# A change to a kernel

A Trainium2 kernel in Tile. Each change is traced through the code before it is run; then its result is given, and at the end why.

## The inputs

From the reference program:

~~~python
D_MODEL = 1024
BATCH = 1
SEQ = 256
DEPTH = 1
N_META = 16
ATTN_HEADS = 4
ATTN_HEAD_DIM = 64
ATTN_VALUE_DIM = 2 * ATTN_HEAD_DIM
ATTN_WIDTH = ATTN_HEADS * ATTN_VALUE_DIM
CONV_WIDTH = D_MODEL - ATTN_WIDTH
CONV_K = 3
MIX_WIDTH = ATTN_WIDTH + CONV_WIDTH
IN_PROJ_WIDTH = 3 * ATTN_WIDTH + 3 * CONV_WIDTH
N_EXPERTS = 16
EC_CAPACITY_FACTOR = 2
D_FF_EXPERT = 2 * D_MODEL
ROPE_THETA = 10000.0
Q_BLOCK = 128
NORM_EPS = 1e-6
N_BRANCHES = 4
BRANCH_WIDTH = 512
D_FF = 4 * D_MODEL
DN_HEADS = 4
DN_HEAD_DIM = 128
DN_CONV = 4
DN_CHUNK = 64
MLA_HEADS = 4
MLA_Q_RANK = 256
MLA_KV_RANK = 128
MLA_NOPE = 128
MLA_ROPE = 64
MLA_V = 128
MLA_QK_DIM = MLA_NOPE + MLA_ROPE
SG_GROUPS = 4
SG_GROUP_DIM = 128
SG_CHUNK = 128
FOX_HEADS = 4
FOX_HEAD_DIM = 128
D_IN = sum(IN_SPLITS)
_drawn_inputs = setup_inputs
def setup_inputs(seed=0):
    out = dict(first_inputs(seed))
    for name, value in second_inputs(seed + 1).items():
        if name != "x":
            out[name + "_2"] = value
    return out
def setup_inputs(seed=0):
    import zlib
    import numpy as np
    out = dict(_drawn_inputs(seed))
    spreads = {}
    factors = {'lambda_q1': 8.0,
     'attn_subln_g': 3.729,
     'ffn_norm_g': 3.964,
     'mla_q_norm_g_2': 6.351,
     'mla_kv_norm_g_2': 3.432,
     'mla_qk_q_g_2': 6.075,
     'mla_qk_k_g_2': 6.016,
     'fox_q_norm_g_2': 4.181,
     'fox_k_norm_g_2': 4.613,
     'dn_out_norm_g_2': 3.466,
     'sg_v_norm_g_2': 4.938,
     'sg_b_s_2': 3.411}
    for name, (base, spread) in spreads.items():
        noise = np.random.default_rng([zlib.crc32(name.encode()), seed]).standard_normal(out[name].shape)
        drawn = base * np.exp(spread * noise) if base else spread * noise
        out[name] = __import__('jax').numpy.asarray(drawn.astype(out[name].dtype))
    for name, factor in factors.items():
        out[name] = (out[name] * factor).astype(out[name].dtype)
    return out
~~~

## The kernel

This version passes the check below. Parts that the changes do not touch are left out, as marked.

~~~python
from contextlib import ExitStack, nullcontext
import numpy as np
import concourse.bass as bass
import concourse.tile as tile
from concourse import mybir
F32 = mybir.dt.float32
F32R = mybir.dt.float32r
BF = mybir.dt.bfloat16
I32 = mybir.dt.int32
AF = mybir.ActivationFunctionType
ALU = mybir.AluOpType
AX = mybir.AxisListType
PSUM = bass.MemoryType.PSUM
EPS = 1e-6
NE = 16
CAP = 34
L1 = 272
TT = ((128, 16), (128, 144), (16, 0))
MR = 48
CONST = {}
def _consts():
    f = np.float32
    out, at = [], 0
    def put(name, a):
        nonlocal at
        a = np.asarray(a, f)
        full = np.zeros((128, a.shape[1]), f)
        full[: a.shape[0]] = a
        CONST[name] = (at, a.shape[1], a.shape[0])
        out.append(full)
        at += a.shape[1]
    i = np.arange(128)
    put("ident", np.eye(128))
    rot = np.zeros((128, 128))
    for b in range(0, 128, 64):
        for j in range(32):
            rot[b + 32 + j, b + j] = -1.0
            rot[b + j, b + 32 + j] = 1.0
    put("rot", rot)
# ... lines 40 to 44 left out
    put("tri", (i[:, None] <= i[None, :]))
    put("ones", np.ones((128, 128)))
    put("iota", np.broadcast_to(np.arange(1, CAP + 1, dtype=f), (128, CAP)))
    return np.concatenate(out, axis=1)
CONSTS1 = _consts()
class Ctx:
    holds = []
def persistent(g, ctx):
    tc, nc = g.tc, g.nc
    g.slots, g.nchunk = [], -1
    g.ws, g.nsplit = [], -1
    g.cst = ctx.enter_context(tc.tile_pool(name="cst", bufs=1))
    g.ident = g.cst.tile([128, 128], F32, name="ident")
# ... lines 58 to 64 left out
def load_ident(g):
    at, n, _ = CONST["ident"]
    g.nc.scalar.dma_start(g.ident, g.I["consts"][:, at : at + n])
def load_const(g, pool, name, tag=None, eng=None):
    at, n, rows = CONST[name]
    t = pool.tile([rows, n], F32, tag=tag or "c_" + name, name="c_" + name)
    (eng or g.nc.sync).dma_start(t, g.I["consts"][:rows, at : at + n])
    return t
class Split:
    def __init__(self, tiles, per, cols):
        self.tiles, self.per, self.cols = tiles, per, cols
    def __getitem__(self, ix):
        p, k = ix[0], ix[1]
        if self.cols:
            lo = ix[2].start
            i = lo // self.per
            return self.tiles[i][p, k, lo - i * self.per : ix[2].stop - i * self.per]
        return self.tiles[k // self.per][(p, k % self.per) + tuple(ix[2:])]
def load(g, src, a, b, loads=1):
    nc = g.nc
    g.nchunk += 1
    pool = g.slots[g.nchunk % len(g.slots)]
    r = pool.tile([128, 2048], F32, tag="raw", name="raw")
    rv = r[:, : a * b].rearrange("p (a b) -> p a b", a=a)
    for i in range(loads):
        ks = slice(i * a // loads, (i + 1) * a // loads)
        nc.sync.dma_start(rv[:, ks], src[:, ks])
    return rv
def chunk(g, src, a, b, cols=False, loads=1):
    nc = g.nc
    rv = load(g, src, a, b, loads)
    if cols:
        n, per = 2, b // 2
        xs = [rv[:, :, i * per : i * per + per] for i in range(2)]
    else:
# ... lines 100 to 123 stand in the diff
    r = pool.tile([128, n], F32, tag=tag, name="rs_r")
    ins = nc.vector.tensor_scalar(t[:rows], ss[:rows], 1.0 / width, EPS, op0=ALU.mult, op1=ALU.add)
    nc.gpsimd.tensor_tensor(r[:rows], t[:rows], g.nhalf[:rows, :n], op=ALU.pow)
    return (r, ins) if first else r
def keep_warm(g, n, ins, p):
    z = g.ident.bitcast(BF)
    with g.tc.issue_after(ins.ins):
        for _ in range(n):
            g.nc.tensor.matmul(p[:, :256], z[:, 0:128], z, start=True, stop=True)
def block1(g):
    tc, nc, I = g.tc, g.nc, g.I
    lam_init = 0.8 - 0.6
    tw = dict(reuse_waits="tile")
    p1 = g.cl.enter_context(tc.tile_pool(name="p1", bufs=1))
    cM = ExitStack()
    w = cM.enter_context(tc.tile_pool(name="w_1", bufs=2, side="right"))
    g.ws, g.nsplit = [w], -1
    px = cM.enter_context(tc.tile_pool(name="px", bufs=1, side="right"))
    x2 = p1.tile([MR, 1024], F32, name="x2")
    xin = [g.h[:, 0], g.h[:, 1], x2]
    vec = p1.tile([128, 21], F32, name="vec")
    cw, fg = vec[:, 0:12].rearrange("p (j k) -> p j k", j=3), vec[:, 12:20]
    convh = px.tile([128, 4, L1], F32R, name="convh")
    convl = px.tile([128, 4, L1], F32R, name="convl")
    hT = px.tile([128, 8, L1], F32, name="hT")
    qT = px.tile([128, 4, L1], F32, tag="qT", name="qT")
    kT = px.tile([128, 4, L1], F32, tag="kT", name="kT")
    with ExitStack() as cA:
        sm = cA.enter_context(tc.tile_pool(name="sm1", bufs=4))
        pA = cA.enter_context(tc.tile_pool(name="pA", bufs=1))
        wA = cA.enter_context(tc.tile_pool(name="wA", bufs=2))
        w3 = cA.enter_context(tc.tile_pool(name="w3", bufs=2))
        ps = cA.enter_context(tc.tile_pool(name="psA", bufs=2, space=PSUM))
        pt = cA.enter_context(tc.tile_pool(name="psT", bufs=2, space=PSUM))
        pz = cA.enter_context(tc.tile_pool(name="psZ", bufs=1, space=PSUM))
        pa = cA.enter_context(tc.tile_pool(name="psO", bufs=2, space=PSUM))
# ... lines 160 to 172 stand in the diff
        nlam = pA.tile([128, 1], F32, name="nlam")
        xh = pA.tile([128, 8, L1], F32R, name="xh")
        xl = pA.tile([128, 8, L1], F32R, name="xl")
        mg = p1.tile([128, 8], F32, name="mg")
        vr = pA.tile([21, 128], F32, name="vr")
        vv = pA.tile([128, 3, 4, 128], F32, name="vv")
        ucv = pA.tile([128, 4, L1 + 2], F32, name="ucv")
        osb = [pA.tile([128, 4, 128], F32, name=f"osb{i}") for i in range(2)]
        osm = pA.tile([128, 128], F32, name="osm")
        R = pA.tile([128, L1], F32, name="R")
        R2 = pA.tile([128, L1], F32, name="R2")
        ones = pA.tile([128, 128], F32, name="ones1")
        zero = wA.tile([128, 128], F32, tag="aT", name="zero")
        nc.vector.memset(zero, 0.0)
        nc.gpsimd.memset(ones, 1.0)
# ... lines 188 to 233 stand in the diff
                    nc.vector.tensor_scalar(
                        dg[i][:rows, :rows], g.ident[:rows, :rows], r[:rows, i : i + 1], None, op0=ALU.mult
                    )
            with tc.issue_after(mm.ins):
                for i, (rows, col) in enumerate(TT):
                    nc.tensor.matmul(p[:, col : col + rows], ones[:rows], dg[i][:rows, :rows], start=True, stop=True)
            nc.vector.tensor_copy(R, p[:, :L1])
            for t in (cos, sin):
                nc.gpsimd.tensor_tensor(t, t, R, op=ALU.mult)
            nc.gpsimd.tensor_tensor(R2, R, R, op=ALU.mult)
            return r
        def rope(dst, p, scale):
            s = w3.tile([128, L1], F32, tag="rs_s", name="rope_s")
            nc.scalar.activation(s, p[:, :L1], AF.Copy, scale=scale)
            rp = pt.tile([128, 512], F32, tag="pt", name="rope_r")
            nc.tensor.matmul(rp[:, :L1], rot, s, start=True, stop=True)
# ... lines 250 to 253 left out
        def softmax_T(s, rows):
# ... lines 255 to 258 left out
            for j in range(2):
                nc.scalar.activation(
                    e[:rows, j], s[:rows, j, :L1], AF.Exp, bias=nm[:rows, j : j + 1], accum_out=sums[:rows, j : j + 1]
# ... lines 262 to 270 left out
            p = pa.tile([128, 512], F32, tag="pt", name="aT_p")
            for kt, (kr, kc) in enumerate(TT):
                nc.tensor.transpose(p[:kr, kt * 128 : kt * 128 + rows], a1[:rows, kc : kc + kr], g.ident[:rows, :rows])
# ... lines 274 to 278 left out
        def attend(h):
            for i, (rows, col) in enumerate(TT[:2]):
                s = pz.tile([128, 2, 512], F32, tag="pz", name="scores")
                for j in range(2):
                    nc.tensor.matmul(
                        s[:rows, j, :L1],
                        qT[64 * j : 64 * j + 64, h, col : col + rows],
                        kT[64 * j : 64 * j + 64, h, :],
# ... lines 287 to 290 left out
                o = pa.tile([128, 512], F32, tag="pt", name="o_p")
                for kt, (kr, kc) in enumerate(TT):
# ... lines 293 to 295 left out
                nc.scalar.activation(osb[i][:, h], o[:rows, :128], AF.Copy)
        def attend_meta():
            s = pz.tile([128, 2, 512], F32, tag="pz", name="scores")
            nc.vector.memset(s[:, :, :L1], 0.0)
            for h in range(4):
                for j in range(2):
                    nc.tensor.matmul(
                        s[32 * h : 32 * h + 16, j, :L1],
                        qT[64 * j : 64 * j + 64, h, 0:16],
                        kT[64 * j : 64 * j + 64, h, :],
# ... lines 306 to 309 left out
            o = pa.tile([128, 512], F32, tag="pt", name="o_p")
            nc.vector.memset(o[:, :128], 0.0)
            for kt, (kr, kc) in enumerate(TT):
# ... lines 313 to 317 left out
            nc.scalar.activation(osm, o[:, :128], AF.Copy)
        def subln(src, n, col, rows):
            sq = wA.tile([128, 4, 128], F32, tag="e", name="osq")[:, :n]
            nc.gpsimd.tensor_tensor(sq, src, src, op=ALU.mult)
            ss = sm.tile([128, 4], F32, tag="oss", name="oss")
            nc.vector.tensor_reduce(ss[:, :n], sq, axis=AX.X, op=ALU.add)
            r = rstd(g, sm, ss[:, :n], 128, n, 128, tag=f"ors{n}")
            nc.vector.tensor_tensor(
                sq, src, r.rearrange("p (h o) -> p h o", o=1).to_broadcast([128, n, 128]), op=ALU.mult
            )
            p = pt.tile([128, 512], F32, tag="pt", name="mixT_p")
            for h in range(n):
                nc.tensor.transpose(p[:, h * 128 : h * 128 + 128], sq[:, h], g.ident)
            pv = p[:, : n * 128].rearrange("p (h t) -> p h t", h=4)[:, :, :rows]
            mh = atth[:, :, col : col + rows]
            nc.scalar.activation(mh, pv, AF.Copy, scale=sub8)
            nc.vector.scalar_tensor_tensor(
                attl[:, :, col : col + rows], pv, sub8, mh.bitcast(F32), op0=ALU.mult, op1=ALU.subtract
            )
        def vblock(b, p):
            s = w3.tile([128, L1], F32, tag="rs_s", name="v_s")
            nc.scalar.activation(s, p[:, :L1], AF.Copy)
            q = pt.tile([128, 512], F32, tag="pt", name="v_p")
            for i, (rows, col) in enumerate(TT):
                nc.tensor.transpose(q[:rows, i * 128 : i * 128 + 128], s[:, col : col + rows], g.ident)
            nc.vector.tensor_tensor(
                vv[:, 0:2, b],
                q[:, 0:256].rearrange("p (a b) -> p a b", a=2),
                r[:, 0:2].rearrange("p (h o) -> p h o", o=1).to_broadcast([128, 2, 128]),
# ... lines 347 to 360 stand in the diff
            nc.vector.tensor_copy(vec, p[:, 0:21])
            nc.vector.tensor_scalar(sub8, vec[:, 20:21], 1.0 - lam_init, None, op0=ALU.mult)
            lp = wA.tile([128, 2, 64], F32, tag="e", name="lp")
            nc.vector.tensor_tensor(lp, lamv[:, 0::2], lamv[:, 1::2], op=ALU.mult)
            ls = pA.tile([128, 2], F32, name="ls")
            nc.vector.tensor_reduce(ls, lp, axis=AX.X, op=ALU.add)
            le = pA.tile([128, 2], F32, name="le")
            nc.scalar.activation(le, ls, AF.Exp)
            nc.vector.tensor_tensor(nlam, le[:, 1:2], le[:, 0:1], op=ALU.subtract)
            nc.vector.tensor_scalar(nlam, nlam, -lam_init, None, op0=ALU.add)
        lamv = pA.tile([128, 4, 64], F32, name="lamv")
        kinds = {"q": 0, "k": 512, "v": 1024, "x": 1536, "b": 2048, "c": 2560}
# ... lines 373 to 402 stand in the diff
                    rope(kT[:, b], p, 1.0)
                elif kd == "v":
                    vblock(b, p)
# ... lines 406 to 411 stand in the diff
                    u = ucv[:, b, 1 : L1 + 1]
                    nc.vector.tensor_tensor(u, p[:, :L1], u, op=ALU.mult)
                    nc.gpsimd.tensor_tensor(u, u, R2, op=ALU.mult)
                else:
                    t = w3.tile([128, L1], F32, tag="rs_s", name="cv")
                    nc.scalar.activation(t, ucv[:, b, 0:L1], AF.Copy, scale=cw[:, 0, b : b + 1])
                    for tap in (1, 2):
                        nc.vector.scalar_tensor_tensor(
                            t, ucv[:, b, tap : tap + L1], cw[:, tap, b : b + 1], t, op0=ALU.mult, op1=ALU.add
                        )
                    nc.gpsimd.tensor_tensor(t, t, R, op=ALU.mult)
# ... lines 423 to 433 stand in the diff
    g.Sg = rx.tile([128, 2, 8, 64], F32, name="Sg")
    nc.gpsimd.memset(g.xg, 0.0)
    nc.gpsimd.memset(g.Sg, 0.0)
    g.S = rx.tile([128, 2, 8, CAP], F32R, name="S")
    g.Sm = rx.tile([MR, 8, CAP], F32R, name="Sm")
    g.pos = rx.tile([128, 3, NE], F32, tag="pos", name="pos")
    g.aff = aff = rx.tile([128, 3, NE], F32, tag="aff", name="aff")
    with ExitStack() as c1:
        pB = c1.enter_context(tc.tile_pool(name="pB", bufs=1, **tw))
        po = c1.enter_context(tc.tile_pool(name="psO", bufs=2, space=PSUM, **tw))
        pt = c1.enter_context(tc.tile_pool(name="psR", bufs=4, space=PSUM, **tw))
# ... lines 445 to 447 left out
        nc.vector.tensor_tensor(gw, gw, fg.rearrange("p (k o) -> p k o", o=1).to_broadcast([128, 8, NE]), op=ALU.mult)
        tri = pB.tile([128, 128], BF, name="tri")
        trim = pB.tile([16, MR], BF, name="trim")
        one = pB.tile([128, 128], BF, name="one")
        nc.vector.tensor_copy(tri, trif)
        nc.vector.memset(trim, 0.0)
        nc.vector.tensor_copy(trim[:, 0:16], trif[:16, :16])
        nc.vector.tensor_copy(trim[:, 32:48], trif[:16, :16])
        nc.vector.memset(one, 1.0)
        four = pB.tile([128, NE], F32, name="four")
        nc.vector.tensor_tensor(four, g.ident[:, 0:NE], g.ident[:, 32 : 32 + NE], op=ALU.add)
        for a in (64, 96):
            nc.vector.tensor_tensor(four, four, g.ident[:, a : a + NE], op=ALU.add)
# ... lines 461 to 466 left out
        sqj = pB.tile([128, 256], BF, name="sqj")
        def logits(ds):
            ins = None
            for d in ds[::-1]:
                c = 32 * (d % 4)
                with tc.issue_after(ins.ins) if ins else nullcontext():
                    i = nc.tensor.matmul(lgT[c : c + NE, :L1], gw[:, d], hT[:, d], start=(d < 4), stop=(d > 3))
                ins = ins or i
        for c in range(4):
            cs = slice(c * 256, c * 256 + 256)
            wh, wl = chunk(g, I["w_out"][0][:, cs].rearrange("(k p) f -> p k f", p=128), 8, 256, cols=True)
            for j in range(2):
                d = 2 * c + j
                js = slice(j * 128, j * 128 + 128)
                o = po.tile([128, 512], F32, tag="po", name="wo_p")
                for n, k in enumerate((4, 5, 6, 7, 0, 1, 2, 3)):
                    mh, ml = (atth, attl) if k < 4 else (convh, convl)
                    nc.tensor.matmul(o[:, :L1], wh[:, k, js], mh[:, k % 4], start=(n == 0), stop=False)
                    nc.tensor.matmul(o[:, :L1], wh[:, k, js], ml[:, k % 4], start=False, stop=False)
                    nc.tensor.matmul(o[:, :L1], wl[:, k, js], mh[:, k % 4], start=False, stop=(n == 7))
                nc.vector.tensor_tensor(hT[:, d], o[:, :L1], hT[:, d], op=ALU.add)
            if c:
                logits(((0, 1, 2, 3), (4, 5), (6, 7))[c - 1])
            p = pt.tile([128, 512], F32, tag="pt", name="h_p")
            pm = pt.tile([128, 512], F32, tag="pt", name="hm_p")
            for j in range(2):
                d = 2 * c + j
                hm3 = pB.tile([128, MR], F32, tag="hm3", bufs=2, name="hm3")
                nc.gpsimd.tensor_copy(hm3.rearrange("p (o t) -> p o t", o=3), mb(hT[:, d, 0:16], 3))
                for i, (rows, col) in enumerate(TT[:2]):
                    u = p[:, i * 256 + j * 128 : i * 256 + j * 128 + 128]
                    nc.tensor.transpose(u, hT[:, d, col : col + rows], g.ident)
                nc.tensor.transpose(pm[:MR, j * 128 : j * 128 + 128], hm3, g.ident)
# ... lines 500 to 502 left out
            for i in range(3):
                rows, src = (MR, pm[:MR, :256]) if i == 2 else (128, p[:, i * 256 : i * 256 + 256])
                last = nc.scalar.activation(sqj[:rows], src, AF.Square, accum_out=ss[:rows, i, c : c + 1])
            if c < 3:
                nc.vector.tensor_copy(g.h[:, :, cs], p.rearrange("p (t f) -> p t f", t=2))
                nc.vector.tensor_copy(x2[:, cs], pm[:MR, :256])
        for i, (rows, col) in enumerate(TT):
            ins = nc.tensor.matmul(tok[:rows, i], lgs[:, col : col + rows], four, start=True, stop=True)
        warm(g.W[0], ins)
        cM.close()
        if g.dbg and "h1" in g.dbg:
            nc.sync.dma_start(g.dbg["h1"][0:16], x2[0:16])
# ... lines 515 to 526 left out
        r, ins = rstd(g, pB, ss3, 128, 3, 1024, tag="r3", first=True)
        nc.vector.tensor_reduce(nb, tok, axis=AX.X, op=ALU.max)
        nc.vector.tensor_tensor(z, tok, b3(nb), op=ALU.subtract)
        ins = nc.vector.tensor_tensor(z, z, b3(r), op=ALU.mult)
        with tc.issue_after(ins.ins):
            nc.vector.tensor_copy(g.h[:, :, cs], p.rearrange("p (t f) -> p t f", t=2))
        ins = nc.scalar.activation(aff, z, AF.Exp)
        with tc.issue_after(ins.ins):
            nc.scalar.activation(x2[:, cs], pm[:MR, :256], AF.Copy)
# ... lines 536 to 539 left out
        affT_p = pt.tile([128, 512], F32, tag="pt", name="affT_p")
        for i, (rows, col) in enumerate(TT):
            ins = nc.tensor.transpose(affT_p[:NE, col : col + rows], aff[:rows, i], g.ident[:rows, :rows])
        warm(g.W[1], ins)
        affT = pB.tile([NE, L1], F32, name="affT")
        sel = pB.tile([NE, L1], F32, name="sel")
        selm = pB.tile([NE, MR], F32, name="selm")
        m8 = pB.tile([NE, 8], F32, name="m8")
        for n in range(5):
            src = affT if n else affT_p[:NE, :L1]
            nc.vector.max(m8, src)
# ... lines 551 to 560 stand in the diff
            if i == 2:
                src, rows = selm, MR
            nc.tensor.transpose(p[:rows, i * NE : i * NE + NE], src, g.ident[:NE, :NE])
        st3 = pB.tile([128, 3, NE], BF, name="selT")
        nc.vector.tensor_copy(st3[:MR, 2], p[:MR, 2 * NE : 3 * NE])
        nc.vector.tensor_copy(st3[:, 0:2], p[:, : 2 * NE].rearrange("p (t e) -> p t e", t=2))
        pp = pt.tile([128, 512], F32, tag="pt", name="pos_p")
        nc.tensor.matmul(pp[:MR, 2 * NE : 3 * NE], trim, st3[:16, 2], start=True, stop=True)
        for i in range(2):
# ... lines 570 to 573 left out
            ins = nc.tensor.matmul(o, tri, st3[:, i], start=False, stop=True)
        warm(g.W[2], ins)
        ins = nc.vector.tensor_tensor(
            g.pos[:, 0:2], pp[:, : 2 * NE].rearrange("p (t e) -> p t e", t=2), st3[:, 0:2], op=ALU.mult
        )
        with tc.issue_after(ins.ins):
            nc.vector.tensor_tensor(g.pos[:MR, 2], pp[:MR, 2 * NE : 3 * NE], st3[:MR, 2], op=ALU.mult)
        g.hh, g.hl = [], []
        ph = c1.enter_context(tc.tile_pool(name="hs", bufs=2, side="right", **tw))
        for i in range(2):
            a = rt.tile([128, 1024], F32R, tag=f"hh{i}", name=f"hh{i}")
            b = rt.tile([128, 1024], F32R, tag=f"hl{i}", name=f"hl{i}")
            hs = ph.tile([128, 1024], F32, tag="hs", name="hs")
            with tc.issue_after(late):
                nc.scalar.activation(a, g.h[:, i], AF.Copy, scale=r[:, i : i + 1])
            with tc.issue_after(late):
                nc.scalar.activation(hs, g.h[:, i], AF.Copy, scale=r[:, i : i + 1])
            nc.gpsimd.tensor_tensor(b, hs, a.bitcast(F32), op=ALU.subtract)
            g.hh.append(a)
            g.hl.append(b)
        g.hm = rt.tile([MR, 1024], F32R, tag="hm", name="hm")
        ml = slice(32, 48)
        with tc.issue_after(late):
            nc.scalar.activation(g.hm, x2, AF.Copy, scale=r[:MR, 2:3])
        with tc.issue_after(late):
            nc.scalar.activation(x2[ml], x2[ml], AF.Copy, scale=r[ml, 2:3])
        nc.gpsimd.tensor_tensor(g.hm[ml], x2[ml], g.hm[ml].bitcast(F32), op=ALU.subtract)
def places(g, hf):
    nc = g.nc
    es = slice(hf * 8, hf * 8 + 8)
    io = g.iota.rearrange("p (o c) -> p o c", o=1)
    ps = g.pos[:, :, es].rearrange("p t (e o) -> p t e o", o=1)
    for i in range(3):
        rows = MR if i == 2 else 128
        nc.vector.tensor_tensor(
            g.Sm if i == 2 else g.S[:, i],
            io[:rows].to_broadcast([rows, 8, CAP]),
            ps[:rows, i].to_broadcast([rows, 8, CAP]),
            op=ALU.is_equal,
        )
def weigh(g, hf):
    es = slice(hf * 8, hf * 8 + 8)
    for i in range(2):
        ins = g.nc.gpsimd.tensor_tensor(
            g.Sg[:, i, :, 0:CAP],
            g.S[:, i].bitcast(F32),
            g.aff[:, i, es].rearrange("p (e o) -> p e o", o=1).to_broadcast([128, 8, CAP]),
# ... lines 621 to 623 left out
def gather(g, ps):
    nc = g.nc
    parts = [(h[i], g.S[:, i]) for i in range(2) for h in (g.hh, g.hl)] + [(g.hm, g.Sm)]
    for k in range(8):
        p = ps.tile([128, 512], F32, tag="mt", name="gat_p")
        o = p[:, : 8 * CAP]
        for n, (h, S) in enumerate(parts):
# ... lines 631 to 634 left out
        xg = g.xg[:, k, :, 0:CAP]
        if k % 2:
            nc.scalar.activation(xg, pv, AF.Copy, scale=g.fg[:, k : k + 1])
        else:
            nc.vector.tensor_scalar(xg, pv, g.fg[:, k : k + 1], None, op0=ALU.mult)
def moe(g, pc):
    tc, nc, I = g.tc, g.nc, g.I
    HALF = (slice(0, 64), slice(64, 128))
    with ExitStack() as c:
        wk = c.enter_context(tc.tile_pool(name="wkm", bufs=2))
        ps = c.enter_context(tc.tile_pool(name="psm", bufs=2, space=PSUM))
        def pair(p, x, w, first, last):
            for n in range(2):
                nc.tensor.matmul(p[HALF[n]], x, w[:, n * 512 : n * 512 + 512], start=first, stop=last)
        for e in range(g.NEXP):
            if e == 0:
                places(g, 0)
                gather(g, ps)
                last = weigh(g, 0)
            if e == min(8, g.NEXP - 1):
                with tc.issue_after(last.ins):
                    q2 = params2(g, pc)
            if e == min(10, g.NEXP - 1):
                with tc.issue_after(g.last.ins), tc.issue_after(g.lastv.ins):
                    params2_calc(g, q2, *(ps.tile([128, 512], F32, tag="mt", name="ws_p") for _ in range(2)))
            sT_p = ps.tile([128, 512], F32, tag="mt", name="sT_p")
            for i in range(2):
                for n in range(2):
                    nc.tensor.matmul(
                        sT_p[HALF[n], i * 128 : i * 128 + 128], g.Sg[:, i, e % 8], g.ident, start=True, stop=True
# ... lines 665 to 667 left out
            hT = wk.tile([128, 16, 64], F32, tag="hT", bufs=1, name="hT")
            for fh in range(2):
                for nm, weights in (("g", I["w_gate"]), ("u", I["w_up"])):
                    p = ps.tile([128, 512], F32, tag="p" + nm, bufs=1, name="p" + nm)
                    for kq in range(4):
                        w = load(
# ... lines 674 to 688 left out
                    pt = ps.tile([128, 512], F32, tag="mt", name="gT_p")
                    for j in range(4):
                        js = slice(j * 128, j * 128 + 128)
                        nc.tensor.transpose(pt[:, js], s[:, js], g.ident)
                    if nm == "g":
                        sl = wk.tile([128, 512], F32, tag="sl", name="sl")
                        nc.scalar.activation(sl, pt, AF.Silu)
                    else:
                        h = hT[:, fh * 8 : fh * 8 + 8].rearrange("p (n j) c -> p j n c", n=2)
                        pv, sv = (x.rearrange("p (j n c) -> p j n c", j=4, n=2) for x in (pt, sl))
                        nc.vector.tensor_tensor(h, sv, pv, op=ALU.mult)
            if e == 7:
                places(g, 1)
                gather(g, ps)
                last = weigh(g, 1)
            py = ps.tile([128, 512], F32, tag="py", bufs=2, name="py")
            for q in range(8):
                w = load(g, I["w_down"][0, e, q * 256 : (q + 1) * 256].rearrange("(k p) f -> p k f", p=128), 2, 1024)
                for kk in range(2):
                    K = q * 2 + kk
                    pair(py, hT[:, K], w[:, kk], K == 0, K == 15)
            ys = wk.tile([128, 512], F32, tag="s", name="ys")
            g.last = nc.scalar.activation(ys, py, AF.Copy)
            for i in range(2):
                pn = [ps.tile([128, 512], F32, tag="mt", name="cmb_p") for _ in range(2)]
# ... lines 714 to 722 left out
def _consts2():
    f = np.float32
    out, at = [], 0
    def put(name, a):
        nonlocal at
        a = np.asarray(a, f)
        CONST[name] = (at + CONSTS1.shape[1], a.shape[1], 128)
        out.append(np.broadcast_to(a, (128, a.shape[1])))
        at += a.shape[1]
# ... lines 732 to 747 left out
def params2(g, pool):
    nc, I = g.nc, g.I
    q = Ctx()
    dma = nc.sync.dma_start
    def row(name, src, n):
        t = pool.tile([128, n], F32, name="r_" + name)
        dma(t, src.broadcast_to([128, n]))
        return t
    q.inv = load_const(g, pool, "inv")
    q.tri0 = load_const(g, g.rt, "tri", tag="hh1")
    q.rows = g.rt.tile([98, 128], F32, tag="hl0", name="p_rows")
# ... lines 759 to 761 left out
    def vec(src):
        n = src.shape[0]
        dma(q.rows[q.n : q.n + n], src)
# ... lines 765 to 791 left out
    q.half = pool.tile([128, 2, 128], F32, name="half")
# ... lines 793 to 797 left out
def params2_calc(g, q, pw, pw2):
# ... lines 799 to 801 left out
    nc.tensor.transpose(pw[:, 0:98], q.rows, g.ident[:98, :98])
# ... lines 803 to 805 left out
    for gi in range(4):
        nc.tensor.transpose(pw2[:, gi * 128 : gi * 128 + 128], q.sgw[:, gi], g.ident)
    nc.vector.tensor_tensor(q.wsT, v4(pw2), mb(q.tri0), op=ALU.mult)
    nc.gpsimd.memset(q.half, 0.0)
    for c in range(2):
        nc.gpsimd.memset(q.half[64 * c : 64 * c + 64, c], 1.0)
# ... lines 812 to 820 left out
    c3 = float(np.float32(rest - c2))
    for c in (c1, c2, c3):
# ... lines 823 to 829 left out
def hb(ap, n=4):
    rows = ap.shape[0]
    return ap.rearrange("p (h o) -> p h o", o=1).to_broadcast([rows, n, 128])
def mb(ap, n=4):
    rows, c = ap.shape
    return ap.rearrange("p (o c) -> p o c", o=1).to_broadcast([rows, n, c])
def v4(ap, n=4):
    return ap.rearrange("p (h c) -> p h c", h=n)
BANK = dict(pj="pj", ml="pj", tr="pt", dl="pd", sg="pt", at="pa", ao="pa")
BANK["as"] = "pa"
BANKS = dict(pj=3, pt=2, pd=1, pa=2)
# ... lines 841 to 844 left out
def block2(g, q):
    tc, nc, I = g.tc, g.nc, g.I
    TS = [slice(0, 128), slice(128, 256)]
# ... lines 848 to 851 left out
    with ExitStack() as c0:
        sm = c0.enter_context(tc.tile_pool(name="sm2", bufs=3, **tw))
        raw_pool(g, c0, "raw_2", g.RAW2, side="right", **tw)
        g.ws, g.nsplit = [c0.enter_context(tc.tile_pool(name="w_2", bufs=4, side="right", **tw))], -1
# ... lines 856 to 858 left out
        px = c1.enter_context(tc.tile_pool(name="px2", bufs=1, **tw))
        cP = ExitStack()
        pq = {tag: cP.enter_context(tc.tile_pool(name=tag + "2", bufs=n, space=PSUM)) for tag, n in BANKS.items()}
        def bank(role, name):
            tag = BANK[role]
            return pq[tag].tile([128, 512], F32, tag=tag, name=name)
        xh = px.tile([128, 8, 256], F32R, name="x2h")
        xl = px.tile([128, 8, 256], F32R, name="x2l")
        def to_T(hn, gain, xh, xl, ptp):
            done = []
            for k in range(8):
                p = ptp("nT_p")
                for t in range(2):
                    nc.tensor.transpose(p[:, TS[t]], hn[t][:, k * 128 : (k + 1) * 128], g.ident)
# ... lines 873 to 882 left out
        for n in range(2):
            ns = slice(n * 512, n * 512 + 512)
            for t in range(2):
                z = tn.tile([128, 512], BF, tag="z", name="f_z")
                e = nc.vector if n and t else nc.gpsimd
                hold1 = e.tensor_tensor(ys[t][:, ns], g.h[:, t, ns], fg[:, ns], op=ALU.mult)
# ... lines 889 to 895 left out
        hold2 = nc.vector.scalar_tensor_tensor(ms[:, 1], ms[:, 0], EPS, ms[:, 1], op0=ALU.mult, op1=ALU.add)
# ... lines 897 to 907 left out
        hv = {"1": hold1, "2": hold2, "3": hold4, "0": None}
        ha = {"1": getattr(g, "last", None), "2": hold3, "0": None}
        g.holds = [(ha[x], hv[y], nc.vector) for x, y in zip(*str(g.NH).split("9"))]
        to_T(hn, q.n1, xh, xl, lambda nm: bank("tr", nm))
        cN.close()
        W = I["w_in_2"][0]
# ... lines 914 to 931 left out
        def proj_A(col, n, done, ticks=g.TK):
            for c in range(0, n, 256):
                wh, wl = chunk(g, W[:, col + c : col + c + 256].rearrange("(k p) f -> p k f", p=128), 8, 256, cols=True)
                for j in range(2):
                    p = bank("pj", "pA_p")
                    o = p[:, :256]
                    js = slice(j * 128, j * 128 + 128)
# ... lines 939 to 944 left out
        def proj_B(col, n):
            ps = [bank("pj", "pB_p") for _ in range(2)]
            for kh in range(2):
                wh, wl = chunk(
# ... lines 949 to 960 left out
        pm = c1.enter_context(tc.tile_pool(name="mg2", bufs=1))
        mg = pm.tile([128, 8, 256], F32, name="merged")
        at, end = CONST["tri"][0], CONST["inv"][0]
        cs = pm.tile([128, end - at], F32, name="consts")
# ... lines 965 to 970 left out
        pD = c1.enter_context(tc.tile_pool(name="pD", bufs=1))
# ... lines 972 to 978 left out
        def slot(tag, shape, dt=F32):
# ... lines 980 to 987 left out
        def row_rstd(x, n, width, norm):
            sq = junk(width)
# ... lines 990 to 1011 left out
        qT = pD.tile([128, 4, 256], F32, tag="sC", name="dn_qT")
        kT = pD.tile([128, 4, 256], F32, tag="sA", name="dn_kT")
# ... lines 1014 to 1028 left out
        def delta():
# ... lines 1030 to 1042 left out
            for t in range(2):
                nc.tensor.matmul(gp[:, t * 4 : t * 4 + 4], q.bt, gg[:, t], start=True, stop=True)
                nc.tensor.matmul(gp[:, 8 + t * 4 : 12 + t * 4], q.bo, gg[:, t], start=True, stop=True)
                for c in range(2):
                    at = 16 + 8 * t + 4 * c
# ... lines 1048 to 1062 left out
            kd = pD.tile([128, 2, 4, 128], F32, name="kd")
# ... lines 1064 to 1180 left out
            for c in range(4):
# ... lines 1182 to 1208 left out
                for h in range(4):
                    hs = slice(h * 128, h * 128 + 128)
# ... lines 1211 to 1282 left out
        def latent_c():
            ml.cTh = slot("vn", [128, 3, 256], F32R)
            ml.cTl = slot("gu", [128, 3, 256], F32R)
            for t in range(2):
                y = heads("hml", "ml_y").rearrange("p h c -> p (h c)")[:, :384]
                ss = sm.tile([128, 2], F32, tag="ml_ss", name="ml_ss")
                src = abk[t][:, 8:392]
# ... lines 1290 to 1307 left out
        def latent_q():
            ml.qnT = slot("fq", [128, 4, 256])
            ml.qrT = slot("fB0", [128, 2, 256])
            wh, wl = chunk(g, I["mla_w_uq_2"][0].rearrange("(k p) f -> p k f", p=128), 2, 768)
# ... lines 1312 to 1332 left out
        def latent_k():
# ... lines 1334 to 1336 left out
            wh, wl = chunk(g, I["mla_w_ukv_2"][0].rearrange("(k p) f -> p k f", p=128), 1, 1024)
            for t in range(2):
# ... lines 1339 to 1353 left out
                sq = junk(128)
# ... lines 1355 to 1382 left out
        def fox_qk(col, dst, gn):
            ps = proj_B(col, 512)
# ... lines 1385 to 1390 left out
        def fox_v():
            ps = proj_B(4552, 256)
            for t in range(2):
                nc.scalar.activation(fx.v[:, t, 0:2], v4(ps[t][:, :256], 2), AF.Copy)
            ps = proj_B(4808, 260)
# ... lines 1396 to 1430 left out
        def spatial_v():
            sg.v = slot("vn", [128, 2, 4, 128])
            ps = proj_B(3016, 512)
# ... lines 1434 to 1476 left out
        def merge(br, a, b):
            bh, bl = br
            def branch(i, dq):
                wh, wl = chunk(
                    g, I["w_branch_2"][0, i, :, dq * 256 : dq * 256 + 256].rearrange("(k p) f -> p k f", p=128), 4, 256, cols=True
                )
                for j in range(2):
                    js = slice(j * 128, j * 128 + 128)
# ... lines 1485 to 1536 left out
        bb = new_branch()
# ... lines 1538 to 1540 left out
        ps = proj_B(1536, 512)
# ... lines 1542 to 1559 left out
        pj = c4.enter_context(tc.tile_pool(name="pj4", bufs=4 - g.PT, space=PSUM))
        ptn = c4.enter_context(tc.tile_pool(name="pt4", bufs=g.PT, space=PSUM))
        with ExitStack() as c3:
            po = c3.enter_context(tc.tile_pool(name="po", bufs=1, space=PSUM))
            acc = [[po.tile([128, 512], F32, name=f"wo2_{t}{n}") for n in range(2)] for t in range(2)]
            for kc in range(4):
                wh, wl = chunk(
                    g, I["w_out_2"][0, kc * 256 : kc * 256 + 256].rearrange("(k p) f -> p k f", p=128), 2, 1024
                )
                order = [(t, n, kk) for kk in range(2) for t in range(2) for n in range(2)]
# ... lines 1570 to 1586 left out
        if True:
# ... lines 1588 to 1593 left out
                keep_warm(g, g.W[4], ins, ptn.tile([128, 512], F32, tag="pt", name="warm"))
            done = to_T(
                [g.h[:, t] for t in range(2)], q.n2, fh, fl, lambda nm: ptn.tile([128, 512], F32, tag="pt", name=nm)
# ... lines 1597 to 1601 left out
            def ff1(f):
                wh, wl = chunk(g, I["w_ff1_2"][0, :, f * 256 : f * 256 + 256].rearrange("(k p) f -> p k f", p=128), 8, 256, cols=True)
                hs = []
                for j in range(2):
                    js = slice(j * 128, j * 128 + 128)
# ... lines 1607 to 1621 left out
            hs = ff1(0)
# ... lines 1623 to 1632 left out
            for f in range(16):
# ... lines 1634 to 1636 left out
                wh, wl = chunk(g, I["w_ff2_2"][0, f * 256 : f * 256 + 256].rearrange("(k p) f -> p k f", p=128), 2, 1024)
                order = [(j, t, n) for j in range(2) for t in range(2) for n in range(2)]
# ... lines 1639 to 1648 left out
                hs = nxt
# ... lines 1650 to 1654 left out
def body(tc, I, out, dbg=None, hin=None, nexp=NE, N1=12, N2=4, N3=2, W=1445102400, NH=112290033, HF=24, PT=2, LEAD=2, NA=0, TK=3, FP=1, SB=2, RAW2=3, H1=1, W0=16060600):
# ... lines 1656 to 1658 left out
    g.NH, g.HF, g.PT, g.LEAD, g.NA, g.TK, g.FP, g.first = NH, HF, PT, LEAD, NA, TK, FP, None
    g.tc, g.nc, g.I, g.out, g.dbg, g.NEXP, g.BRB = tc, tc.nc, I, out, dbg, nexp, 1
# ... lines 1661 to 1696 left out
def kernel(**inputs):
# ... lines 1698 to 1700 left out
    arrays, I = {}, {}
    for name in _INS + ["consts"]:
        a = CONSTS if name == "consts" else np.ascontiguousarray(inputs[name])
        arrays[f"in_{name}_dram"] = a
        I[name] = nc.dram_tensor(f"in_{name}_dram", a.shape, mybir.dt.from_np(a.dtype), kind="ExternalInput").ap()
# ... lines 1706 to 1710 left out
~~~

## The check

Each version is built for the chip and then run in the instruction-level simulator with its race detector on. The run must end, and the outputs must be finite and agree with the reference within bounds. A version can fail by a data race, a semaphore race, a deadlock, NaN or inf, wrong values, a read of memory that it has not written, or a refusal by the build. The simulator fills memory that was never written with NaN and refuses most reads of bytes that still belong to an earlier tile. Tile gives a tile its slot at its first write; tiles of one tag take their slots in the order in which the code first writes them, while other ready work may be reordered; a deadlock over slots is found when the kernel is built.

## Change 1, to the kernel above

~~~diff
--- before.py
+++ after.py
@@ -100,24 +100,21 @@
         per = max(1, a // 2)
         n = a // per
         xs = [rv[:, i * per : i * per + per] for i in range(n)]
-    hs, ls = [], []
-    for x in xs:
-        aa, bb = x.shape[1], x.shape[2]
-        g.nsplit += 1
-        w = g.ws[g.nsplit % len(g.ws)]
-        h = w.tile([128, 1024], F32R, tag="wh", name="wh")[:, : aa * bb].rearrange("p (a b) -> p a b", a=aa)
-        l = w.tile([128, 1024], F32R, tag="wl", name="wl")[:, : aa * bb].rearrange("p (a b) -> p a b", a=aa)
-        ha, hv, ve = g.holds.pop(0) if g.holds else (None, None, nc.vector)
-        with g.tc.issue_after(ha.ins) if ha else nullcontext():
-            if ha == hv != None:
-                nc.vector.tensor_copy(h, x)
-            else:
-                g.lastw = nc.scalar.activation(h, x, AF.Copy)
-        with g.tc.issue_after(hv.ins) if hv else nullcontext():
-            ve.tensor_tensor(l, x, h.bitcast(F32), op=ALU.subtract)
-        hs.append(h)
-        ls.append(l)
+    hs, ls = zip(*(split(g, x)[:2] for x in xs))
     return Split(hs, per, cols), Split(ls, per, cols)
+def split(g, x):
+    nc = g.nc
+    aa, bb = x.shape[1], x.shape[2]
+    g.nsplit += 1
+    w = g.ws[g.nsplit % len(g.ws)]
+    h = w.tile([128, 1024], F32R, tag="wh", name="wh")[:, : aa * bb].rearrange("p (a b) -> p a b", a=aa)
+    l = w.tile([128, 1024], F32R, tag="wl", name="wl")[:, : aa * bb].rearrange("p (a b) -> p a b", a=aa)
+    ha, hv, ve = g.holds.pop(0) if g.holds else (None, None, nc.vector)
+    with g.tc.issue_after(ha.ins) if ha else nullcontext():
+        a = nc.scalar.activation(h, x, AF.Copy)
+    with g.tc.issue_after(hv.ins) if hv else nullcontext():
+        b = ve.tensor_tensor(l, x, h.bitcast(F32), op=ALU.subtract)
+    return h, l, a, b
 def rstd(g, pool, ss, rows, n, width, tag="rs", first=False):
     nc = g.nc
     t = pool.tile([128, n], F32, tag=tag + "t", name="rs_t")
@@ -160,13 +157,13 @@
         mgr = wA.tile([8, 128], F32, tag="aT", name="mgr")
         load_ident(g)
         nc.sync.dma_start(xin[0], I["x"][0, 0:128])
+        nc.scalar.dma_start(x2[0:16], I["meta_tokens"])
+        nc.sync.dma_start(xin[1], I["x"][0, 128:256])
         nc.scalar.dma_start(mgr, I["mix_norm_g"][0].rearrange("(k p) -> k p", p=128))
-        nc.sync.dma_start(xin[1], I["x"][0, 128:256])
-        nc.scalar.dma_start(x2[0:16], I["meta_tokens"])
+        w0 = load(g, I["w_in"][0][:, 0:256].rearrange("(k p) f -> p k f", p=128), 8, 256, 2)
         gw = p1.tile([128, 8, NE], F32, name="gw")
-        nc.scalar.dma_start(gw, I["w_router"][0].rearrange("(k p) e -> p k e", p=128))
-        trif = load_const(g, p1, "tri", eng=nc.scalar)
-        g.iota = load_const(g, p1, "iota", eng=nc.scalar)
+        trif = p1.tile([128, 128], F32, name="c_tri")
+        g.iota = p1.tile([128, CAP], F32, name="c_iota")
         c3 = pA.tile([128, 128 + 2 * L1], F32, name="c3")
         rot, cos, sin = c3[:, 0:128], c3[:, 128 : 128 + L1], c3[:, 128 + L1 :]
         sub8 = pA.tile([128, 1], F32, name="sub8")
@@ -188,46 +185,72 @@
         nc.gpsimd.memset(ucv[:, :, 0:1], 0.0)
         nc.gpsimd.memset(ucv[:, :, L1 + 1 :], 0.0)
         zp = pz.tile([128, 2, 512], F32, tag="pz", name="ptx")
-        pk = [pool.tile([128, 512], F32, tag="pt", name="ptx") for pool in (pt, pt, pa, pa)]
-        pk += [zp[:, 0], zp[:, 1]] + [ps.tile([128, 512], F32, tag="ps", name="ptx") for _ in range(2)]
+        pk = [ps.tile([128, 512], F32, tag="ps", name="ptx") for _ in range(2)]
+        pk += [pool.tile([128, 512], F32, tag="pt", name="ptx") for pool in (pt, pt, pa, pa)]
+        pk += [zp[:, 0], zp[:, 1]]
         for _ in range(g.W0[0]):
             nc.tensor.matmul(pk[7][:, :256], zero.bitcast(BF)[:, :128], zero.bitcast(BF), start=True, stop=True)
+        sq = pA.tile([128, 1024], BF, name="sqx")
+        ssx = pA.tile([128, 3], F32, name="ssx")
+        nc.gpsimd.memset(ssx, 0.0)
+        sq0 = nc.scalar.activation(sq, xin[0], AF.Square, accum_out=ssx[:, 0:1])
+        def turn(i):
+            rows, col = TT[i]
+            for k in range(8):
+                nc.tensor.transpose(
+                    pk[k][:, col : col + rows], xin[i][:rows, k * 128 : (k + 1) * 128], g.ident[:rows, :rows]
+                )
+        turn(0)
         pm = pk[6]
         mgt = nc.tensor.transpose(pm[:, 504:512], mgr, g.ident[:8, :8])
         nc.vector.tensor_copy(mg, pm[:, 504:512])
-        sq = pA.tile([128, 1024], BF, name="sqx")
-        ssx = pA.tile([128, 3], F32, name="ssx")
-        nc.gpsimd.memset(ssx, 0.0)
-        nc.scalar.activation(sq, xin[0], AF.Square, accum_out=ssx[:, 0:1])
-        for i, (rows, col) in ((0, TT[0]), (2, TT[2])):
-            for k in range(8):
-                with tc.issue_after(mgt.ins):
-                    nc.tensor.transpose(
-                        pk[k][:, col : col + rows], xin[i][:rows, k * 128 : (k + 1) * 128], g.ident[:rows, :rows]
-                    )
-        rows, col = TT[1]
-        for k in range(8):
-            nc.tensor.transpose(pk[k][:, col : col + rows], xin[1][:, k * 128 : (k + 1) * 128], g.ident)
-            a = nc.scalar.activation(xh[:, k], pk[k][:, :L1], AF.Copy, scale=mg[:, k : k + 1])
-            lastl = nc.vector.scalar_tensor_tensor(
+        turn(2)
+        turn(1)
+        last = sq0, None
+        def one_after(eng, fn):
+            nonlocal last
+            with tc.issue_after(last[eng].ins) if last[eng] else nullcontext():
+                ins = fn()
+            last = (ins, last[1]) if eng == 0 else (last[0], ins)
+        def xsplit(k):
+            one_after(0, lambda: nc.scalar.activation(xh[:, k], pk[k][:, :L1], AF.Copy, scale=mg[:, k : k + 1]))
+            one_after(1, lambda: nc.vector.scalar_tensor_tensor(
                 xl[:, k], pk[k][:, :L1], mg[:, k : k + 1], xh[:, k].bitcast(F32), op0=ALU.mult, op1=ALU.subtract
-            )
-            if k == 3:
-                ins, g.holds = lastl, [(a, None, nc.gpsimd)]
-        g.holds.append((ins, ins, nc.vector))
-        last = a, lastl
+            ))
+        def keep(k):
+            if k % 2:
+                one_after(1, lambda: nc.vector.tensor_copy(hT[:, k], pk[k][:, :L1]))
+            else:
+                one_after(0, lambda: nc.scalar.activation(hT[:, k], pk[k][:, :L1], AF.Copy))
+        def wsplit(i):
+            nonlocal last
+            g.holds = [(last[0], last[1], nc.vector)]
+            h, l, a, b = split(g, w0[:, 4 * i : 4 * i + 4])
+            last = a, b
+            return h, l
+        for k in (0, 1, 2, 3):
+            xsplit(k)
+        w0a = wsplit(0)
+        for k in (0, 1):
+            keep(k)
+        for k in (4, 5, 6, 7):
+            xsplit(k)
+        w0b = wsplit(1)
+        w0 = Split([w0a[0], w0b[0]], 4, False), Split([w0a[1], w0b[1]], 4, False)
+        def square(i):
+            rows = TT[i][0]
+            one_after(0, lambda: nc.scalar.activation(
+                sq[:rows], xin[i][:rows], AF.Square, accum_out=ssx[:rows, i : i + 1]
+            ))
         def token_norm(mm):
-            with tc.issue_after(last[0].ins):
-                for i in (1, 2):
-                    rows = TT[i][0]
-                    ins = nc.scalar.activation(sq[:rows], xin[i][:rows], AF.Square, accum_out=ssx[:rows, i : i + 1])
-            with tc.issue_after(ins.ins):
-                for k in (6, 0, 2, 4):
-                    nc.scalar.activation(hT[:, k], pk[k][:, :L1], AF.Copy)
+            keep(2)
+            keep(3)
+            square(1)
+            square(2)
+            for k in (5, 7, 4, 6):
+                keep(k)
             p = pt.tile([128, 512], F32, tag="pt", name="R_p")
             with tc.issue_after(last[1].ins):
-                for k in (7, 1, 3, 5):
-                    nc.vector.tensor_copy(hT[:, k], pk[k][:, :L1])
                 r = rstd(g, pA, ssx, 128, 3, 1024, tag="rx")
                 dg = [wA.tile([128, 128], F32, tag=t, name="r_dg") for t in ("e", "e", "aT")]
                 for i, (rows, col) in enumerate(TT):
@@ -347,14 +370,20 @@
                 op=ALU.mult,
             )
             nc.vector.tensor_scalar(vv[:16, 2, b], q[:16, 256:384], r[:16, 2:3], None, op0=ALU.mult)
-        def small_loads():
+        def rope_loads():
             at = CONST["rot"][0]
             nc.sync.dma_start(c3, I["consts"][:, at : at + 128 + 2 * L1])
+        def small_loads():
             nc.sync.dma_start(vr[0:12], I["conv_w"][0].rearrange("j (k p) -> (j k) p", p=128))
             nc.sync.dma_start(vr[12:20], I["ffn_norm_g"][0].rearrange("(k p) -> k p", p=128))
             nc.sync.dma_start(vr[20:21], I["attn_subln_g"])
             for i, n in enumerate(("lambda_q1", "lambda_k1", "lambda_q2", "lambda_k2")):
                 nc.sync.dma_start(lamv[:, i], I[n].broadcast_to([128, 64]))
+        def late_loads():
+            nc.sync.dma_start(gw, I["w_router"][0].rearrange("(k p) e -> p k e", p=128))
+            for t, n in ((trif, "tri"), (g.iota, "iota")):
+                at, cols, rows = CONST[n]
+                nc.sync.dma_start(t, I["consts"][:rows, at : at + cols])
         def small_math():
             p = pt.tile([128, 512], F32, tag="pt", name="vec_p")
             nc.tensor.transpose(p[:, 0:21], vr, g.ident[:21, :21])
@@ -373,30 +402,44 @@
         order = [(kd, hf) for hf in range(2) for kd in "qkv"] + [(kd, hf) for hf in range(2) for kd in "cxb"]
         for kd, hf in order:
             base = kinds[kd] + hf * 256
-            first = (kd, hf) == order[0]
-            wh, wl = chunk(
-                g,
-                I["w_in"][0][:, base : base + 256].rearrange("(k p) f -> p k f", p=128),
-                8,
-                256,
-                cols=not first,
-                loads=2 if first else 1,
-            )
-            if first:
+            nth = order.index((kd, hf))
+            if nth == 0:
+                wh, wl = w0
+                pq = [ps.tile([128, 512], F32, tag="ps", name="proj_p") for _ in range(2)]
+                for half in range(2):
+                    for w, x in ((wh, xh), (wh, xl), (wl, xh)):
+                        for j in range(2):
+                            for k in range(4 * half, 4 * half + 4):
+                                ins = nc.tensor.matmul(
+                                    pq[j][:, :L1], w[:, k, j * 128 : j * 128 + 128], x[:, k],
+                                    start=(k == 0 and w is wh and x is xh), stop=(k == 7 and w is wl),
+                                )
+                r = token_norm(ins)
+            else:
+                wh, wl = chunk(
+                    g, I["w_in"][0][:, base : base + 256].rearrange("(k p) f -> p k f", p=128), 8, 256, cols=True
+                )
+            if nth == 1:
+                rope_loads()
+            if nth == 3:
                 small_loads()
-            if (kd, hf) == order[1]:
+            if nth == 5:
+                late_loads()
+            if nth == 4:
                 small_math()
             for j in range(2):
                 b = hf * 2 + j
-                p = ps.tile([128, 512], F32, tag="ps", name="proj_p")
-                js = slice(j * 128, j * 128 + 128)
-                terms = [(k, w, x) for k in range(8) for w, x in ((wh, xh), (wh, xl), (wl, xh))]
-                if first:
-                    terms.sort(key=lambda t: (t[1] is wl, t[2] is xl))
-                for n, (k, w, x) in enumerate(terms):
-                    ins = nc.tensor.matmul(p[:, :L1], w[:, k, js], x[:, k], start=(n == 0), stop=(n == 23))
-                if first and j == 0:
-                    r = token_norm(ins)
+                if nth == 0:
+                    p = pq[j]
+                else:
+                    p = ps.tile([128, 512], F32, tag="ps", name="proj_p")
+                    js = slice(j * 128, j * 128 + 128)
+                    for k in range(8):
+                        for w, x in ((wh, xh), (wh, xl), (wl, xh)):
+                            nc.tensor.matmul(
+                                p[:, :L1], w[:, k, js], x[:, k], start=(k == 0 and x is xh and w is wh),
+                                stop=(k == 7 and w is wl),
+                            )
                 if kd == "q":
                     rope(qT[:, b], p, 0.125)
                 elif kd == "k":
@@ -406,6 +449,11 @@
                     attend(b)
                     if b == 3:
                         attend_meta()
+                        atth = px.tile([128, 4, L1], F32R, tag="qT", name="atth")
+                        attl = px.tile([128, 4, L1], F32R, tag="kT", name="attl")
+                        subln(osm.rearrange("p (o c) -> p o c", o=1), 1, 0, 16)
+                        for i in range(2):
+                            subln(osb[i], 4, TT[i][1], 128)
                 elif kd == "c":
                     nc.scalar.activation(ucv[:, b, 1 : L1 + 1], p[:, :L1], AF.Copy)
                 elif kd == "x":
@@ -423,11 +471,6 @@
                     nc.vector.tensor_tensor(t, p[:, :L1], t, op=ALU.mult)
                     nc.scalar.activation(convh[:, b], t, AF.Copy)
                     nc.vector.tensor_tensor(convl[:, b], t, convh[:, b].bitcast(F32), op=ALU.subtract)
-        atth = px.tile([128, 4, L1], F32R, tag="qT", name="atth")
-        attl = px.tile([128, 4, L1], F32R, tag="kT", name="attl")
-        subln(osm.rearrange("p (o c) -> p o c", o=1), 1, 0, 16)
-        for i in range(2):
-            subln(osb[i], 4, TT[i][1], 128)
     g.nslot2 and raw_pool(g, g.cl, "raw_l", g.nslot2, **tw)
     g.rx = rx = g.cl.enter_context(tc.tile_pool(name="rx", bufs=1, **tw))
     g.xg = rx.tile([128, 8, 8, 64], F32, name="xg")
@@ -551,10 +594,8 @@
             if n == 4:
                 nc.vector.memset(m8[:, CAP - 32 :], -1.0)
             nc.vector.match_replace(affT, m8, src, -1.0)
-        nc.vector.tensor_scalar(sel, affT, 0.0, None, op0=ALU.is_lt)
-        nc.vector.tensor_scalar(
-            selm.rearrange("p (o t) -> p o t", o=3), mb(affT[:, 0:16], 3), 0.0, None, op0=ALU.is_lt
-        )
+        nc.scalar.activation(sel, affT, AF.Relu, scale=-1.0)
+        nc.scalar.activation(selm.rearrange("p (o t) -> p o t", o=3), mb(affT[:, 0:16], 3), AF.Relu, scale=-1.0)
         p = pt.tile([128, 512], F32, tag="pt", name="sel_p")
         for i, (rows, col) in enumerate(TT):
             src = sel[:, col : col + rows]
~~~

### Trace

1. The hunks, in order.
- `chunk`: the split body moves into `split(g, x)`. The branch `if ha == hv != None` and the name `g.lastw` go. Tags `wh`, `wl`.
- Head loads: the DMAs of `x2`, `xin[1]` and `mgr` change order. `w0 = load(...)` takes raw slot 0 early. `gw`, `trif` and `g.iota` become bare tiles.
- Banks: `pk` is reordered (`ps` pair first). New `turn`, `one_after`, `xsplit`, `keep`, `wsplit`, `square`. `token_norm` calls `keep` and `square`.
- Loads: `small_loads` loses the `c3` DMA to `rope_loads`. `late_loads` fills `gw`, `trif`, `g.iota`.
- Projection loop: trip 0 has its own matmul nest; the loads are placed by `nth`.
- `subln` moves inside the loop, after `attend_meta()`.
- Router: `sel` and `selm` come from `AF.Relu` with `scale=-1.0`.

2. `split`. Does any printed line still need what was removed? `chunk` unpacks `zip(*(split(g, x)[:2] for x in xs))`, so `hs` and `ls` are tuples, and `Split` only indexes them. No printed line reads `g.lastw`; the left-out lines cannot be checked. The removed vector copy served the old hold `(ins, ins, nc.vector)`, which this change also deletes. The arithmetic of h and l is the same.

3. `w0`. `load(g, ..., 8, 256, 2)` gives [128, 8, 256]. `wsplit(0)` takes `w0[:, 0:4]`, `wsplit(1)` takes `w0[:, 4:8]`, each 1024 columns, filling a [128, 1024] tile. `w0` is rebound to the pair of `Split` only after both calls, so the closure reads the raw view both times. In trip 0, `w[:, k, ...]` picks `tiles[k // 4]` at `k % 4`: k = 0 is tile 0 row 0, k = 5 is tile 1 row 1, k = 7 is tile 1 row 3. Tag `wh` has two slots, and both are held until the matmuls read them.

4. PSUM slots. Could `pq` wait for ever on the two `ps` slots held by `pk[0]` and `pk[1]`? Their readers are `xsplit(0)`, `xsplit(1)`, `keep(0)` and `keep(1)`, all coded before the first matmul. `keep(0)` sits on ScalarE behind the first weight split, `keep(1)` on VectorE behind the first subtract; neither needs a projection result. The slots come free. `R_p` needs a `pt` slot, held by `pk[2]` and `pk[3]`; `keep(2)` and `keep(3)` precede it in `token_norm` and need only ordered predecessors. No cycle appears.

5. Bank contents. `mgr` goes to `pm[:, 504:512]` of `pk[6]`, and `turn` writes columns 0 to 271 there, so the ranges are disjoint. The Trainium skill's PSUM page says that clearing written-bits leaves the data in place, and no matmul accumulates in these banks, so the transposes survive one another. `hT` rows 0, 1, 2, 3, 5, 7, 4, 6 are all written by `keep`.

6. Accumulation in trip 0. For `pq[0]`, start holds only at half 0, (wh, xh), k = 0, and stop only at half 1, (wl, xh), k = 7. The middle trip, half 0 (wl, xh), has neither. That is 24 matmuls per bank, and each `pq[j]` has a bank of its own. The later trips start at k = 0 with (wh, xh) and stop at k = 7 with `wl`, the last term.

7. `c3`. Who writes `rot`, `cos` and `sin` before their first read? They are views of `c3 = pA.tile([128, 128 + 2 * L1], ...)`. The only printed writer from memory is `nc.sync.dma_start(c3, I["consts"][...])`, now in `rope_loads()`, which is called under `if nth == 1`. `order[0]` is ("q", 0) and `order[1]` is ("k", 0).
Trip nth = 0 by hand: `wh, wl = w0`; 48 matmuls; `r = token_norm(ins)`. Inside `token_norm`, after `nc.vector.tensor_copy(R, p[:, :L1])`, comes `for t in (cos, sin): nc.gpsimd.tensor_tensor(t, t, R, op=ALU.mult)`. Those two read 272 columns each of `c3` that no instruction has written.
The same trip ends with `rope(qT[:, b], p, 0.125)` for b = 0 and 1, whose `nc.tensor.matmul(rp[:, :L1], rot, s, ...)` reads `rot`, columns 0 to 127 of `c3`, also unwritten.
Only then, at nth = 1, is the DMA into `c3` traced.

8. Could scheduling rescue step 7 by running the DMA early? The multiply is an earlier access to the same tile in code order. The DMA then writes what the multiply read and wrote, so Tile orders the DMA after it. No schedule puts the load first. Before the change, `small_loads()` ran under `if first`, ahead of `token_norm`, and held this DMA. Even apart from the unwritten bytes, the DMA at nth = 1 would replace the scaled `cos` and `sin` by unscaled ones for k.

9. `small_loads` and `small_math`. The first is at nth = 3 and the second at nth = 4, so `vr` and `lamv` are written before they are read there. `small_math` writes `nlam` and `sub8`. `attend(b)` runs first in a "v" trip, nth = 2, with b = 0 and 1. Whether it reads `nlam` lies in the left-out lines of `softmax_T`; if it does, that is a second early read. `sub8` is read in `subln`, at nth = 5, after nth = 4. `cw` is read only from nth = 6 on.

10. `late_loads` at nth = 5 writes `gw`, `trif` and `g.iota`. `gw` is first read at the `fg` multiply, `trif` at `nc.vector.tensor_copy(tri, trif)`, `g.iota` in `places`. All come after the loop.

11. `subln` at b = 3. `atth` and `attl` reuse tags `qT` and `kT`. The last reads of `qT` and `kT` are in `attend(3)` and `attend_meta()`, both coded before it, so the slots can be released. `osb` and `osm` are written by then. The names are bound in `block1`, where the later w_out loop reads them.

12. `sel` by Relu. `affT` holds -1.0 where `match_replace` marked an entry and positive affinities elsewhere. Relu of the negation gives 1.0 and 0.0, as `is_lt` did. Input and output are SBUF, legal on ScalarE; the broadcast view has a zero step on a source, and the shapes match.

13. Weighing. Step 7 is met on every schedule, in the first projection trip: GpSimd reads `cos` before any instruction has written it. Step 9's possible read of `nlam` comes two trips later. Poison from `c3` would also show as NaN further on, but the read of unwritten memory is the earlier event. The forecast is that this version fails on a read of the never-written `c3`, with NaN as the other way it might be reported.

Verdict before the run: it reads memory that it has not written, or goes out of bounds (chance of passing: 3 in 100).

### Result

The version read memory that it had not written, or went out of bounds.

~~~text
RuntimeError: Attempt to read data for sbuf tensor c3_120 (id: 21) accessed memory that's uninitialized
~~~

## Trying a fix

Step 7 found it: `c3_120` is its tile `c3`, whose DMA sits at nth = 1 behind trip 0's reads. `rope_loads()` must precede `token_norm`. Step 9's likely early read of `nlam` also requires `small_math()` before `attend(0)`, so both small calls move up too.

~~~diff
--- before.py
+++ after.py
@@ -406,4 +406,5 @@
             if nth == 0:
                 wh, wl = w0
+                rope_loads()
                 pq = [ps.tile([128, 512], F32, tag="ps", name="proj_p") for _ in range(2)]
                 for half in range(2):
@@ -421,10 +422,8 @@
                 )
             if nth == 1:
-                rope_loads()
-            if nth == 3:
                 small_loads()
             if nth == 5:
                 late_loads()
-            if nth == 4:
+            if nth == 2:
                 small_math()
             for j in range(2):
~~~

`c3` is now written before `token_norm` scales `cos` and `sin` and before `rope` reads `rot`, and no later DMA replaces the scaled values. `vr` and `lamv` are filled at nth = 1, and `nlam` and `sub8` at nth = 2, before `attend(0)`. No tile is added. `vec_p` and `lp` take rotating slots earlier, whose holders have earlier readers. The remaining risk is a second fault in left-out lines that the first one hid. Chance of passing: 86 in 100.

The patched version passed the check.

The run confirms that `c3` is written before its first read, and it reached the outputs with the right values, though it was not run on a chip. The patch cures the fault. It gives up the later places of three calls; the head, beside the load of `w0`, would also do for `c3`. The `nlam` moves rest on left-out lines of `softmax_T`, and no run tested them alone, so it is not shown that step 9 requires them.

## Why change 1 failed

The deciding rule is the stated check that a version can fail by a read of memory that it has not written; here the read of `c3` was refused. Before the change, `small_loads()` under `if first` put the DMA ahead of `token_norm`, so one load preceded the one scaling by `R`.

A chip would be harmed too (not run), by the code's own order: the q blocks of trip 0 would be rotated with leftover bytes, and the late DMA would leave k and the later q blocks with `cos` and `sin` unscaled by `R`.

The trace in hindsight. The forecast of the trace was right. Step 7 decided it by walking trip 0, and step 8 shut out a rescue by reordering. The first result settles only that `c3` was read before it was written.

Step 9's doubt about `nlam` rests on left-out lines of `softmax_T`, and the first run stopped at `c3`. The patched version writes `nlam` before `attend(0)`, so its pass leaves open whether the late `small_math()` was a fault. Step 10's first reads also pass over left-out lines.

To carry over. When a change moves a load into a later trip of an unrolled loop, list every view of the loaded tile and find the first trip that reads any of them, closures such as a norm helper included. An in-place scaling of the tile also has to stay after its load.
